# A change to a kernel

A Trainium2 kernel in raw Bass. Each change is traced through the code before it is run; then its result is given, and at the end why.

## The inputs

From the reference program:

~~~python
D_MODEL = 1024
BATCH = 1
SEQ = 256
DEPTH = 2
GRID_W = 64
CTX_LEN = 256
BRANCH_WIDTH = D_MODEL // 2
N_BRANCH = 3
HEAD_DIM = 64
NA_HEADS = BRANCH_WIDTH // HEAD_DIM
NA_KH_MAX = 8
NA_KW = 16
ROPE_THETA = 10000.0
NEG_INF = -1e30
POOL_WINDOWS = (2, 4, 8, 16)
POOL_GROUPS = len(POOL_WINDOWS)
POOL_GROUP_DIM = BRANCH_WIDTH // POOL_GROUPS
HY_ORDER = 2
HY_SHORT = 3
HY_EMB_DIM = 33
HY_FILTER_HIDDEN = 64
HY_MIN_DECAY = math.log(1e-2) / 0.3
HY_MAX_DECAY = math.log(1e-2) / 1.5
N_EXPERTS = 16
N_GROUPS = 4
EXPERTS_PER_GROUP = N_EXPERTS // N_GROUPS
TOP_K = 2
EXPERT_FF = D_MODEL // 2
N_MOD = 6
RMS_EPS = 1e-6
POOL_OFF = 3 * BRANCH_WIDTH
HY_OFF = POOL_OFF + BRANCH_WIDTH
GATE_OFF = HY_OFF + (HY_ORDER + 1) * BRANCH_WIDTH
IN_WIDTH = GATE_OFF + N_BRANCH * D_MODEL
kernel_name = 'hybrid_natten_pool_hyena_moe_dit'
~~~

The reference program's inputs, by name, type and shape:

~~~text
x: float32 [1, 256, 1024]
c: float32 [1, 1024]
ctx: float32 [1, 256, 1024]
c_ctx: float32 [1024]
norm1_g: float32 [2, 1024]
norm2_g: float32 [2, 1024]
w_mod: float32 [2, 1024, 6144]
b_mod: float32 [2, 6144]
w_in: float32 [2, 1024, 6656]
rpb: float32 [2, 8, 15, 31]
pool_w: float32 [2, 4, 128, 128]
pool_scale: float32 [2, 512]
hy_short_w: float32 [2, 3, 1536]
hy_short_b: float32 [2, 1536]
hy_w1: float32 [2, 33, 64]
hy_b1: float32 [2, 64]
hy_freq: float32 [2, 64]
hy_w2: float32 [2, 64, 64]
hy_b2: float32 [2, 64]
hy_w3: float32 [2, 64, 2048]
hy_skip: float32 [2, 2, 512]
w_branch: float32 [2, 3, 512, 1024]
w_out: float32 [2, 1024, 1024]
w_router: float32 [1024, 16]
router_bias: float32 [16]
w_gate_e: float32 [2, 16, 1024, 512]
w_up_e: float32 [2, 16, 1024, 512]
w_down_e: float32 [2, 16, 512, 1024]
final_g: float32 [1024]
~~~

## The kernel

This version passes the check below. Parts that the changes do not touch are left out, as marked.

~~~python
from contextlib import ExitStack
import concourse.bass as bass
from concourse import mybir
P = 128
D = 1024
DK = D // P
SEQ = 256
CTX = 256
NT = SEQ + CTX
DEPTH = 2
BW = D // 2
BK = BW // P
HEADS = 8
DH = 64
GRID = 64
KW = 16
E_N = 16
FF = 512
# ... lines 19 to 24 left out
HY_O = 2
# ... lines 26 to 37 stand in the diff
OUT_C = 4
# ... lines 39 to 44 stand in the diff
C_SB = C_TAP + NTAP * 12
C_SKIP = C_SB + 12
C_FILT = C_SKIP + HY_O * BK
C_N = C_FILT + 3
# ... lines 49 to 53 left out
def build(nc, a, out):
    ctx = ExitStack()
    with ctx:
        def sb(name, shape, dt=F32):
            return ctx.enter_context(nc.sbuf_tensor(name, shape, dt))
        def sem(name):
            return ctx.enter_context(nc.semaphore(name))
        def sems(name, n=DEPTH):
            return [sem(f"{name}{i}") for i in range(n)]
        def both(name):
            return [sem(name)] * DEPTH
        def tcols(l):
            return NT if l == 0 else SEQ
        def streams(l):
            return 2 if l == 0 else 1
        h_rows = [nc.dram_tensor(f"h_rows{l}", [NT, D], F32).ap() for l in range(DEPTH)]
        y_rows = [nc.dram_tensor(f"y_rows{l}", [E_N * tcols(l), D], F32).ap() for l in range(DEPTH)]
# ... lines 71 to 77 stand in the diff
        ident, perm, tri, ones = (square[:, i, :] for i in range(4))
        rope = sb("rope", [P, 2, SEQ])
        colmask = sb("colmask", [P, GRID])
        edge = sb("edge", [P, BK, 16])
        nyq = sb("nyq", [P, 2])
        sel2 = sb("sel2", [P, 2])
        csil = sb("csil", [P, DK, 32])
        slot0 = sb("slot0", [P, E_N])
        tok_id = sb("tok_id", [P, 4])
        par = [sb(f"par{l}", [P, C_N]) for l in range(DEPTH)]
        fin_g = sb("fin_g", [P, DK])
        cc = sb("cc", [P, 3, DK * 2])
        poolw = sb("poolw", [P, BK, P])
        wrt = sb("wrt", [P, DK, E_N])
        rbias = sb("rbias", [P, E_N])
        mods = sb("mods", [P, MOD_T, 2])
# ... lines 94 to 100 stand in the diff
            return mix[:, o:o + n]
        ys = area(0, 6144).rearrange("p (n c t) -> p n c t", n=3, c=BK)
# ... lines 103 to 105 left out
        kT = area(6144, 2048).rearrange("p (c t) -> p c t", c=BK)
        vtok = area(8192, 2048).rearrange("p (j f) -> p j f", j=4)
# ... lines 108 to 114 stand in the diff
        fw1 = area(3328, 64)[0:HY_E, :]
        fw2 = area(3392, 64)[0:HY_H, :]
        fhid = area(3456, 3 * 256).rearrange("p (i t) -> p i t", i=3)
        fpm = area(4352, 2048).rearrange("p (i j c) -> p i j c", i=2, j=2)
        fraw = area(6400, 2048).rearrange("p (i j c) -> p i j c", i=2, j=2)
# ... lines 120 to 127 stand in the diff
        ypool = work[:, 2048:4096].rearrange("p (c t) -> p c t", c=BK)
        zt = work[:, 0:1024].rearrange("p (j c) -> p j c", j=2)
        hy_y = work[:, 1024:3072].rearrange("p (f c) -> p f c", f=4)
        hy_t = work[:, 3072:4096].rearrange("p (i c) -> p i c", i=2)
        qrot = area(14336, 1024).rearrange("p (c t) -> p c t", c=BK)
        krot = area(15360, 1024).rearrange("p (c t) -> p c t", c=BK)
        rtmp = area(16384, 512).rearrange("p (i t) -> p i t", i=2)
        prob = work[:, 0:2048].rearrange("p (u t) -> p u t", u=4)
        bias = work[:, 2048:2048 + 768].rearrange("p (i s j) -> p i s j", i=2, s=6)
        pstat = work[:, 2816:2816 + 32].rearrange("p (u i) -> p u i", u=4)
        pT_s = area(10240, 3072).rearrange("p (i k t) -> p i k t", i=2, k=6)
# ... lines 139 to 148 left out
        hg = area(8192, 2048).rearrange("p (i d) -> p i d", i=2)
        heT = area(10240, 2048).rearrange("p (i k t) -> p i k t", i=2, k=DK)
        hid = area(12288, 1024).rearrange("p (i f) -> p i f", i=2)
# ... lines 152 to 158 stand in the diff
        bank = [ctx.enter_context(nc.psum_tensor(f"bank{i}", [P, 512], F32)) for i in range(8)]
        s_ld = sem("constants_loaded")
# ... lines 161 to 166 stand in the diff
        s_cs = sem("c_silu")
        f_p = both("filter_pe")
        f_d = both("filter_dve")
# ... lines 170 to 174 left out
        n_sq = sem("norm_squares")
        n_mm = sem("norm_sums")
        n_a = sem("norm_mean")
        n_s = sem("norm_root")
        n_x = sem("norm_scaled")
        n_h = sem("norm_modulated")
        j_pe = sems("proj_products")
        j_c = sems("conv_centre")
        j_d = sems("proj_taken_dve")
        j_a = sems("proj_taken_act")
# ... lines 185 to 188 left out
        y_f = sems("spectrum_ready")
        y_m = sems("spectra_multiplied")
        y_i = sems("inverse_ready")
        y_z = sems("z_updated")
        r_pe = both("rope_swapped")
        r_d = both("rope_ready")
        b_ld = [sems(f"bias_loaded{l}_", 2) for l in range(DEPTH)]
        b_fix = sems("bias_masked")
# ... lines 197 to 204 left out
        g_pe = sems("merge_products")
        g_t = sems("gate_tanh")
        g_d = sems("merge_taken")
# ... lines 208 to 257 left out
        def chunk_src(l, i):
# ... lines 259 to 268 left out
            i -= MERGE_C
# ... lines 270 to 275 stand in the diff
        @block.sync
        def _(sp):
            for dst, name in ((cc[:, 0, :], "c_cols"), (dft_f[:], "dft_f"), (square[:], "square"), (xT[:], "x_cols"),
                              (dft_i[:], "dft_i"), (rope[:], "rope"), (colmask[:], "colmask"), (edge[:], "edge"),
                              (nyq[:], "nyq"), (sel2[:], "sel2"), (slot0[:], "slot0"), (tok_id[:], "tok_id"), (par[0][:], "par0"),
                              (par[1][:], "par1"), (fin_g[:], "fin_g"), (wrt[:], "w_router"), (rbias[:], "router_bias")):
                sp.dma_start(dst, a[name]).then_inc(s_ld, 16)
            for l in range(DEPTH):
                base = l * LAYER_C
                if l:
                    sp.wait_ge(z_x[l - 1], 16)
                sp.dma_start(w3s, a["hy_w3"][l]).then_inc(s_ldl[l], 16)
                sp.dma_start(decay, a["decay"]).then_inc(s_ldl[l], 16)
                sp.dma_start(fz, a["filter_in"]).then_inc(s_ldl[l], 16)
                sp.dma_start(fw1, a["hy_w1"][l]).then_inc(s_ldl[l], 16)
# ... lines 291 to 323 stand in the diff
                        put(at + 2 + h, h, wu, s, h, 4)
                    for h in range(2):
                        put(at + 4 + h, 2 + h, wd, s - 1, h, 2)
                with sp.Fori(0, 7) as i:
                    step(2 * i + 1)
# ... lines 329 to 335 stand in the diff
                with sp.If(most > P):
                    with sp.Fori(0, tcols(l) // P - 1) as r:
                        with sp.Fori(0, E_N) as e:
                            b = r * E_N + e
                            gu = [a[n][l].rearrange("e (k p) n -> p e k n", p=P) for n in ("w_gate_e", "w_up_e")]
                            dn = a["w_down_e"][l].rearrange("e (k p) n -> p e k n", p=P)
# ... lines 342 to 352 stand in the diff
            sp.wait_ge(e_c, 4)
            sp.dma_start(out[0, P:2 * P, :], htok[:, 1, :]).then_inc(e_s, 16)
            sp.wait_ge(e_s, 32)
        @block.gpsimd
        def _(pool):
# ... lines 358 to 369 stand in the diff
                pool.dma_start(slot_tok[l].rearrange("(p x) o -> p (x o)", p=P), zero_ids).then_inc(q_zd[l], 16)
# ... lines 371 to 411 left out
                with pool.If(most > P):
                    with pool.Fori(0, (nt - 1) * E_N) as b:
# ... lines 414 to 418 left out
                        pool.dma_start(y_rows[l][bass.ds(b * P + E_N * P, P), :], yb[:, 0, :]).then_inc(v_s[l], 16)
# ... lines 420 to 425 left out
        def _(pe):
            mm = nc.tensor.matmul
            tp = nc.tensor.transpose
            def norm_pe(inst, cols):
                for k in range(DK):
# ... lines 431 to 441 stand in the diff
                        last = mm(bank[5 + g % 2][:, 2 * c:2 * c + 2], mrow[:, g % 2, c * P:(c + 1) * P], sel2[:],
                                  start=True, stop=True)
                    last.then_inc(m_co[l], 1)
                def mod(g):
                    if g >= 2:
                        pe.wait_ge(m_tk[l], 12 * l + g - 1)
                    for h in range(2):
                        slot = (2 * g + h) % RS
                        pe.wait_ge(ring_full[slot], full_at(base + 2 * g + h))
# ... lines 451 to 481 left out
                mm(bank[1][0:HY_H, 0:SEQ], fw2, fhid[0:HY_H, 1, :], start=True, stop=True).then_inc(f_p[l], 1)
# ... lines 483 to 492 left out
                for g in range(6, 12):
# ... lines 494 to 530 stand in the diff
                       ).then_inc(pw_pe[l], 1)
                pe.wait_ge(j_a[l], 16)
# ... lines 533 to 622 left out
                with pe.Fori(0, 3) as n:
# ... lines 624 to 663 stand in the diff
                for j in range(nt):
# ... lines 665 to 687 left out
                xb = base + PRE_C
                pe.wait_ge(t_ev[l], 2 * nt)
                def rows_t(par_, e, owed):
                    for i in range(2):
                        for k in range(4):
                            last = tp(bank[i][:, k * P:(k + 1) * P], hg[:, par_, (4 * i + k) * P:(4 * i + k + 1) * P],
                                      ident)
                            if owed and i + k == 0:
                                last.then_inc(ring_used, 1)
                    last.then_inc(x_tr[l], 1)
                def gate_up(par_, s, idx, slots):
                    pe.wait_ge(x_ha[l], 16 * l + s + 1)
                    pe.wait_ge(x_hd[l], 16 * l + s + 1)
# ... lines 701 to 709 stand in the diff
                    pe.wait_ge(x_hid[l], 16 * l + s + 1)
                    for k in range(FK):
                        last = tp(bank[4][:, k * P:(k + 1) * P], hid[:, par_, k * P:(k + 1) * P], ident)
                        if owed and k == 0:
                            last.then_inc(ring_used, 1)
                    last.then_inc(x_ht[l], 1)
# ... lines 716 to 726 stand in the diff
                        last.then_inc(x_y[l] if h else ring_used, 1)
                def fulls(off):
                    return [full_at(xb + off + i) for i in range(6)]
                for e in range(2):
# ... lines 731 to 735 left out
                    if e == 0:
# ... lines 737 to 743 stand in the diff
                    if more:
                        pe.wait_ge(x_g[l][1 - par_], 16 * ((s + 1) // 2 + 1) if isinstance(s, int) else
# ... lines 746 to 761 left out
                with pe.If(most > P):
                    pe.nop().then_inc(v_done[l], 1)
                    with pe.Fori(0, (nt - 1) * E_N) as b:
# ... lines 765 to 770 left out
                        pe.wait_ge(v_d[l], b * 6 + 2)
# ... lines 772 to 778 stand in the diff
# ... lines 779 to 783 left out
# ... lines 784 to 790 stand in the diff
                        pe.nop().then_inc(v_done[l], 1)
# ... lines 792 to 809 left out
        def _(act):
            A = nc.scalar.activation
            def norm_act(inst, cols, nstream):
# ... lines 813 to 815 left out
                for k in range(DK):
                    if k >= 2:
                        act.wait_ge(n_mm, inst * DK + k - 1)
                    A(sqb[:, k % 2, 0:cols], xT[:, k, 0:cols], ACT.Square).then_inc(n_sq, 1)
                act.wait_ge(n_a, inst + 1)
                A(nrm[:, 1, 0:cols], nrm[:, 0, 0:cols], ACT.Sqrt).then_inc(n_s, 1)
                for k in range(DK):
                    act.wait_ge(n_x, inst * DK + k + 1)
                    if inst == 4:
                        A(hT[:, k, 0:cols], hT[:, k, 0:cols], ACT.Identity, scale=fin_g[:, k:k + 1]).then_inc(n_h, 1)
                        continue
                    w = inst % 2
                    for s in range(nstream):
                        v = hT[:, k, s * SEQ:(s + 1) * SEQ]
# ... lines 830 to 835 stand in the diff
                T = tcols(l)
                S = streams(l)
# ... lines 838 to 861 stand in the diff
                        A(qT[:, g - 16, 0:T], b[:, 0:T], ACT.Copy, scale=DH ** -0.5).then_inc(j_a[l], 1)
                    elif g < 24:
                        A(kT[:, g - 20, :], b[:, :], ACT.Copy).then_inc(j_a[l], 1)
                    else:
                        h, j = divmod(g - 24, 4)
                        A(vtok[:, j, h * 256:(h + 1) * 256], b[:, 0:256], ACT.Copy).then_inc(j_a[l], 1)
# ... lines 868 to 887 left out
                def evac(h):
# ... lines 889 to 901 left out
                    A(qT[p0:p0 + DH, c, 0:T], bank[7][p0:p0 + DH, 0:T], ACT.Copy).then_inc(a_o[l], 1)
                act.wait_ge(y_z[l], 2 * S * BK)
                exps(0)
                for h in range(HEADS):
                    evac(h)
# ... lines 907 to 917 stand in the diff
                A(rt[:, 1, 0:nt * E_N], bank[6][:, 0:nt * E_N], ACT.Exp, scale=-1.0).then_inc(q_ex[l], 1)
# ... lines 919 to 975 left out
        def _(dve):
# ... lines 977 to 982 left out
            def norm_dve(inst, cols):
                dve.wait_ge(n_mm, (inst + 1) * DK)
                V.tensor_scalar(nrm[:, 0, 0:cols], bank[7][:, 0:cols], 1.0 / D, EPS, ALU.mult, ALU.add).then_inc(n_a, 1)
                dve.wait_ge(n_s, inst + 1)
                link(V.reciprocal(nrm[:, 2, 0:cols], nrm[:, 1, 0:cols]))
                link(V.tensor_tensor(nrm[:, 3, 0:cols], nrm[:, 2, 0:cols], nrm[:, 2, 0:cols], ALU.mult))
                link(V.scalar_tensor_tensor(nrm[:, 3, 0:cols], nrm[:, 0, 0:cols], -0.5, nrm[:, 3, 0:cols],
# ... lines 990 to 997 stand in the diff
# ... lines 998 to 1000 left out
            for l in range(DEPTH):
                T = tcols(l)
# ... lines 1003 to 1066 left out
                for g in range(12):
                    dve.wait_ge(j_c[l], g + 1)
                    dst = hv[:, g, 0:T] if g < 4 else hx[:, (g - 4) // 4, g % 4, 0:T]
                    dst = dst.rearrange("p (s t) -> p s t", t=SEQ)
                    src = bank[g % 4][:, 0:T].rearrange("p (s t) -> p s t", t=SEQ)
# ... lines 1072 to 1078 left out
                for c in range(BK):
# ... lines 1080 to 1084 left out
                    src, dst = ps_a, ps_b
                    for i in range(c):
# ... lines 1087 to 1090 left out
                        src, dst = dst, src
# ... lines 1092 to 1102 left out
                for o in range(HY_O):
                    for s in range(S):
                        if n:
                            dve.wait_ge(y_i[l], BK * n)
                        for h in range(2):
# ... lines 1108 to 1120 left out
                            last.then_inc(y_m[l], 1)
                            dve.wait_ge(y_m[l], 2 * n + h + 1)
                        for c in range(BK):
# ... lines 1124 to 1128 left out
                            V.tensor_tensor(z, hy_t[:, 0, 0:SEQ], hx[:, o, c, s * SEQ:(s + 1) * SEQ], ALU.mult
                                            ).then_inc(y_z[l], 1)
                            dve.wait_ge(y_z[l], BK * n + c + 1)
                        n += 1
                for i, (src, dst) in enumerate(((qT, qrot), (kT, krot))):
                    for c in range(BK):
                        u = i * BK + c
                        dve.wait_ge(r_pe[l], 8 * l + u + 1)
                        link(V.tensor_tensor(rtmp[:, 0, :], bank[6 + u % 2][:, 0:SEQ], rope[:, 1, :], ALU.mult))
                        link(V.tensor_tensor(rtmp[:, 1, :], src[:, c, 0:SEQ], rope[:, 0, :], ALU.mult))
                        V.tensor_tensor(dst[:, c, :], rtmp[:, 0, :], rtmp[:, 1, :], ALU.add).then_inc(r_d[l], 1)
                        dve.wait_ge(r_d[l], 8 * l + u + 1)
                units = units_of[l]
                U = len(units)
                def maxes(h):
                    dve.wait_ge(b_ld[l][h % 2], 16 * (h // 2 + 1))
                    v = bias[:, h % 2]
                    V.tensor_tensor(v, v, colmask[:].unsqueeze(1).to_broadcast([P, 6, GRID]), ALU.add
                                    ).then_inc(b_fix[l], 1)
                    dve.wait_ge(b_fix[l], h + 1)
                    for i, (x, s) in enumerate(units):
                        dve.wait_ge(a_sc[l], h * U + i + 1)
# ... lines 1151 to 1173 left out
                V.memset(merged, 0.0).then_inc(g_d[l], 2)
                dve.wait_ge(g_d[l], 2)
                with dve.Fori(0, 3) as n:
                    for m in range(DK):
                        dve.wait_ge(g_t[l], n * DK + (m + 1))
                        dve.wait_ge(g_pe[l], n * (2 * DK) + (2 * m + 2))
                        dve.wait_ge(g_d[l], n * DK + (m + 2))
                        V.scalar_tensor_tensor(mtmp[:, 0:T], gate_t[:, m % 2, 0:T], 1.0, bank[2 + m % 2][:, 0:T],
                                               ALU.add, ALU.mult).then_inc(dve_c, 1)
                        dve.wait_ge(dve_c, n * DK + (chain[0] + m + 1))
# ... lines 1184 to 1189 stand in the diff
                        v = xT[:, m, s * SEQ:(s + 1) * SEQ]
# ... lines 1191 to 1323 left out
def shape_constants():
# ... lines 1325 to 1355 left out
    idx = np.arange(P) % 32
# ... lines 1357 to 1360 left out
    c["colmask"] = np.tile(np.where(ok, 0.0, -1e30), (2, 1))
    edge = np.ones((BK, 16))
# ... lines 1363 to 1380 left out
def kernel(x, c, ctx, c_ctx, norm1_g, norm2_g, w_mod, b_mod, w_in, rpb, pool_w, pool_scale,
# ... lines 1382 to 1386 left out
    def cols(v):
# ... lines 1388 to 1403 left out
    r, q, slot, k = np.ix_(range(2), range(GRID), range(6), range(GRID))
# ... lines 1405 to 1422 left out
~~~

## The check

Each version is built for the chip and then run in the instruction-level simulator with its race detector on. The run must end, and the outputs must be finite and agree with the reference within bounds. A version can fail by a data race, a semaphore race, a deadlock, NaN or inf, wrong values, a read of memory that it has not written, or a refusal by the build. The simulator fills memory that was never written with NaN and refuses most reads of bytes that still belong to an earlier tile. The race detector takes semaphore waits and drains, with what follows from them, as order. Queue order serves between TensorE's matmuls and transposes, except in the row-tile case below; on another engine it does not order a compute instruction's write after an earlier compute instruction's read, whatever the distance. It also counts as data races, when nothing orders them, two engines on one PSUM bank and 32-partition quadrant, reads included; two matmuls from different row tiles of one tiling mode into one bank and quadrant; and two Pool instructions in which different Q7 cores both read or both write the same 16 partitions, the cores being counted from each operand's start partition. A wait on an engine's compute instruction covers its earlier compute instructions. Most reads of SBUF or PSUM bytes last written under another tensor's name are refused, padding included.

## Change 1, to the kernel above

~~~diff
--- before.py
+++ after.py
@@ -26,12 +26,15 @@
 EPS = 1e-6
 RPB_W = 2 * KW - 1
 F32 = mybir.dt.float32
+F32R = mybir.dt.float32r
 U32 = mybir.dt.uint32
 ALU = mybir.AluOpType
 ACT = mybir.ActivationFunctionType
 AX = mybir.AxisListType
-RS = 6
+RS = 3
 RW = 2048
+WS = 4
+AHEAD = 2
 MOD_C = 24
 IN_C = 14
 MERGE_C = 18
@@ -39,6 +42,8 @@
 PRE_C = MOD_C + IN_C + MERGE_C + OUT_C
 EXP_C = 6 * E_N
 LAYER_C = PRE_C + EXP_C
+HALVES = 2 * (IN_C + 2 * MERGE_C // 3 + OUT_C)
+DIRECT_C = LAYER_C - HALVES // 2
 C_G1, C_G2, C_BMOD = 0, 8, 16
 C_PS = C_BMOD + MOD_T
 C_TAP = C_PS + BK
@@ -71,7 +76,10 @@
         slot_tok = [nc.dram_tensor(f"slot_tok{l}", [E_N * NT, 1], F32).ap() for l in range(DEPTH)]
         ring = sb("ring", [P, RS, RW])
         xT = sb("xT", [P, DK, NT])
-        hT = sb("hT", [P, DK, NT])
+        h_hi = sb("h_hi", [P, DK, NT], F32R)
+        h_lo = sb("h_lo", [P, DK, NT], F32R)
+        w_hi = sb("w_hi", [P, WS, DK, P], F32R)
+        w_lo = sb("w_lo", [P, WS, DK, P], F32R)
         dft_f = sb("dft_f", [P, 2, 512])
         dft_i = sb("dft_i", [P, 4, SEQ])
         square = sb("square", [P, 4, P])
@@ -94,7 +102,7 @@
         gs = sb("gs", [P, 2, DK, 2])
         half_gate = sb("half_gate", [P, DK, 2])
         small = sb("small", [P, 16])
-        MIX = 26624
+        MIX = 22528
         mix = sb("mix", [P, MIX])
         def area(o, n):
             assert o + n <= MIX
@@ -108,7 +116,8 @@
         hx = area(10240, 4096).rearrange("p (o c t) -> p o c t", o=2, c=BK)
         spec = area(14336, 4096).rearrange("p (o f c) -> p o f c", o=2, f=4)
         work = area(18432, 4096)
-        merged = area(22528, 4096).rearrange("p (k t) -> p k t", k=DK)
+        merged = area(6144, 4096).rearrange("p (k t) -> p k t", k=DK)
+        hT = area(10240, 4096).rearrange("p (k t) -> p k t", k=DK)
         w3s = area(0, 2048)[0:HY_H, :]
         decay = area(2048, 1024).rearrange("p (j c) -> p j c", j=2)
         fz = area(3072, 256)[0:HY_E, :]
@@ -120,8 +129,8 @@
         fabs_ = area(8448, 1024).rearrange("p (j c) -> p j c", j=2)
         fnorm = area(9472, 512)
         mrow = area(10240, 1024).rearrange("p (i c) -> p i c", i=2)
-        sqb = area(22528, 1024).rearrange("p (i t) -> p i t", i=2)
-        nrm = area(22528 + 1024, 2048).rearrange("p (i t) -> p i t", i=4)
+        sqb = area(18432, 1024).rearrange("p (i t) -> p i t", i=2)
+        nrm = area(18432 + 1024, 2048).rearrange("p (i t) -> p i t", i=4)
         up = work[:, 0:2 * POOL_L].rearrange("p (s t) -> p s t", s=2)
         ps_a = work[:, 576:576 + 2 * POOL_L].rearrange("p (s t) -> p s t", s=2)
         ps_b = work[:, 1152:1152 + 2 * POOL_L].rearrange("p (s t) -> p s t", s=2)
@@ -152,7 +161,7 @@
         thb = area(13312, 1024).rearrange("p (i f) -> p i f", i=2)
         hidT = area(14336, 1024).rearrange("p (i k t) -> p i k t", i=2, k=FK)
         yb = area(15360, 2048).rearrange("p (i d) -> p i d", i=2)
-        over_w = area(17408, 8192).rearrange("p (i x) -> p i x", i=2)
+        over_w = [area(0, 4096), area(17408, 4096)]
         over_idx = sb("over_idx", [P, 1], U32)
         fa = area(0, 4096).rearrange("p (j d) -> p j d", j=4)
         fb = area(8192, 4096).rearrange("p (j d) -> p j d", j=4)
@@ -161,6 +170,11 @@
         s_ldl = sems("layer_params_loaded")
         ring_full = [sem(f"ring_full{i}") for i in range(RS)]
         ring_used = sem("ring_used")
+        w_h = sem("weight_half_leading")
+        w_l = sem("weight_half_split")
+        w_u = sem("weight_half_used")
+        h_h = sem("operand_leading")
+        h_l = sem("operand_split")
         dve_c = sem("dve_chain")
         act_c = sem("act_chain")
         s_ce = sem("c_exp")
@@ -270,6 +284,13 @@
             return a["w_out"][l].rearrange("(k p) n -> p k n", p=P)[:, :, i * 256:(i + 1) * 256], 8
         def rview(slot, k):
             return ring[:, slot, :].rearrange("p (k n) -> p k n", k=k)
+        def merge_chunk(m):
+            n, r = divmod(m, DK)
+            return 6 * n + 3 * (r // 4) + 2 * (r % 4 // 2)
+        split_c = [MOD_C <= i < PRE_C and not (MOD_C + IN_C <= i < PRE_C - OUT_C and (i - MOD_C - IN_C) % 3 == 1)
+                   for i in range(LAYER_C)]
+        halves_to = [2 * sum(split_c[:i + 1]) for i in range(LAYER_C)]
+        direct_to = [i + 1 - sum(split_c[:i + 1]) for i in range(LAYER_C)]
         def full_at(idx):
             return 16 * (idx // RS + 1)
         block = ctx.enter_context(nc.Block())
@@ -291,33 +312,41 @@
                 sp.dma_start(fw2, a["hy_w2"][l]).then_inc(s_ldl[l], 16)
                 sp.dma_start(poolw[:], a["pool_w"][l].rearrange("g c d -> c g d")).then_inc(s_ldl[l], 16)
                 wm = a["w_mod"][l].rearrange("(h k p) (g n) -> p h k g n", p=P, h=2, n=512)
-                if l == 0:
-                    for j in range(RS):
-                        sp.dma_start(rview(j, 4), wm[:, j % 2, :, j // 2, :]).then_inc(ring_full[j], 16)
-                with sp.Fori(1 if l == 0 else 0, MOD_C // RS) as i:
-                    for j in range(RS):
-                        sp.wait_ge(ring_used, i * RS + (base + j + 1 - RS))
-                        sp.dma_start(rview(j, 4), wm[:, j % 2, :, bass.ds(i * (RS // 2) + j // 2, 1), :]
-                                     ).then_inc(ring_full[j], 16)
+                def slot_free(c):
+                    if c >= RS and split_c[c - RS]:
+                        sp.wait_ge(w_l, l * HALVES + halves_to[c - RS])
+                    elif l or c >= RS:
+                        sp.wait_ge(ring_used, l * DIRECT_C + (direct_to[c - RS] if c >= RS else c + 1 - RS))
+                for j in range(2 * RS):
+                    slot_free(j)
+                    sp.dma_start(rview(j % RS, 4), wm[:, j % 2, :, j // 2, :]).then_inc(ring_full[j % RS], 16)
+                with sp.Fori(1, MOD_C // (2 * RS)) as i:
+                    for j in range(2 * RS):
+                        sp.wait_ge(ring_used, i * (2 * RS) + (l * DIRECT_C + j + 1 - RS))
+                        sp.dma_start(rview(j % RS, 4), wm[:, j % 2, :, bass.ds(i * RS + j // 2, 1), :]
+                                     ).then_inc(ring_full[j % RS], 16)
                 for i in range(PRE_C - MOD_C):
                     src, k = chunk_src(l, i)
                     idx = base + MOD_C + i
-                    sp.wait_ge(ring_used, idx - RS + 1)
+                    slot_free(MOD_C + i)
                     sp.dma_start(rview(idx % RS, k), src).then_inc(ring_full[idx % RS], 16)
                 wg = a["w_gate_e"][l].rearrange("e (h k p) n -> p e h k n", p=P, h=2)
                 wu = a["w_up_e"][l].rearrange("e (h k p) n -> p e h k n", p=P, h=2)
                 wd = a["w_down_e"][l].rearrange("e (h k p) n -> p e h k n", p=P, h=2)
-                def put(idx, slot, w, e, h, k):
-                    sp.wait_ge(ring_used, idx - RS + 1)
-                    sp.dma_start(rview(slot, k), w[:, bass.ds(e, 1), h].rearrange("p e k n -> p (e k) n")
-                                 ).then_inc(ring_full[slot], 16)
-                xb = base + PRE_C
+                xd = l * DIRECT_C + direct_to[PRE_C - 1]
+                def put(c, slot, w, e, h, k):
+                    if isinstance(c, int) and c < RS:
+                        slot_free(PRE_C + c)
+                    else:
+                        sp.wait_ge(ring_used, c + (xd - RS + 1))
+                    sp.dma_start(rview(slot % RS, k), w[:, bass.ds(e, 1), h].rearrange("p e k n -> p (e k) n")
+                                 ).then_inc(ring_full[slot % RS], 16)
                 for h in range(2):
-                    put(xb + h, h, wg, 0, h, 4)
+                    put(h, h, wg, 0, h, 4)
                 for h in range(2):
-                    put(xb + 2 + h, 2 + h, wu, 0, h, 4)
+                    put(2 + h, 2 + h, wu, 0, h, 4)
                 def step(s):
-                    at = s * 6 + (xb - 2)
+                    at = s * 6 - 2
                     for h in range(2):
                         put(at + h, 4 + h, wg, s, h, 4)
                     for h in range(2):
@@ -329,7 +358,7 @@
                     step(2 * i + 2)
                 step(15)
                 for h in range(2):
-                    put(xb + 94 + h, 4 + h, wd, E_N - 1, h, 2)
+                    put(EXP_C - 2 + h, 4 + h, wd, E_N - 1, h, 2)
                 sp.wait_ge(q_ix[l], l + 1)
                 most = sp.value_load(cnt_u[0:1, 0:1], min_val=0, max_val=NT)
                 sp.wait_ge(x_hd[l], 16 * l + 1)
@@ -342,11 +371,11 @@
                             sp.wait_ge(x_y[l], 16 * l + 16)
                             sp.wait_ge(v_done[l], b + 1)
                             for i in range(2):
-                                sp.dma_start(over_w[:, i, :].rearrange("p (k n) -> p k n", k=8),
+                                sp.dma_start(over_w[i].rearrange("p (k n) -> p k n", k=8),
                                              gu[i][:, bass.ds(e, 1)].rearrange("p e k n -> p (e k) n")
                                              ).then_inc(v_w[l], 16)
                             sp.wait_ge(v_pe[l], b * 4 + 2)
-                            sp.dma_start(over_w[:, 0, :].rearrange("p (k n) -> p k n", k=4),
+                            sp.dma_start(over_w[0].rearrange("p (k n) -> p k n", k=4),
                                          dn[:, bass.ds(e, 1)].rearrange("p e k n -> p (e k) n")).then_inc(v_wd[l], 16)
             sp.wait_ge(e_c, 2)
             sp.dma_start(out[0, 0:P, :], htok[:, 0, :]).then_inc(e_s, 16)
@@ -358,12 +387,25 @@
             for l in range(DEPTH):
                 T = tcols(l)
                 nt = T // P
+                def trail(q, slot, x, raw):
+                    pool.wait_ge(w_h, q + 1)
+                    pool.tensor_tensor(w_lo[:, slot], rview(raw, 8)[:, :, x * P:(x + 1) * P],
+                                       w_hi[:, slot].bitcast(F32), ALU.subtract).then_inc(w_l, 1)
+                q0 = l * HALVES
+                for q in range(2 * IN_C + AHEAD):
+                    trail(q0 + q, q % WS, q % 2, (MOD_C + q // 2) % RS)
                 for h in range(HEADS):
                     if h >= 2:
                         pool.wait_ge(a_mx[l], len(units_of[l]) * (h - 1))
                     else:
                         pool.wait_ge(y_z[l], 2 * streams(l) * BK)
                     pool.dma_start(bias[:, h % 2], a["rpb_win"][l, h]).then_inc(b_ld[l][h % 2], 16)
+                m0 = 2 * IN_C
+                with pool.Fori(0, 3) as n:
+                    for m in range(AHEAD, DK + AHEAD):
+                        trail(n * DK + (q0 + m0 + m), m % WS, m % 2, (MOD_C + IN_C + merge_chunk(m)) % RS)
+                for m in range(AHEAD, DK):
+                    trail(q0 + m0 + 3 * DK + m, m % WS, m % 2, (MOD_C + IN_C + MERGE_C + m // 2) % RS)
                 pool.wait_ge(o_d[l], 8 * streams(l))
                 pool.memset(zero_ids, 0.0).then_inc(q_z[l], 1)
                 pool.wait_ge(q_z[l], l + 1)
@@ -431,11 +473,20 @@
                     pe.wait_ge(n_sq, inst * DK + k + 1)
                     mm(bank[7][:, 0:cols], ones, sqb[:, k % 2, 0:cols], start=k == 0, stop=k == DK - 1
                        ).then_inc(n_mm, 1)
+            def mm3(dst, stat, mov, start, stop):
+                first = mm(dst, stat[0], mov[0], start=start, stop=False)
+                mm(dst, stat[1], mov[0], start=False, stop=False)
+                return first, mm(dst, stat[0], mov[1], start=False, stop=stop)
             pe.wait_ge(s_ld, 16 * 17)
             for l in range(DEPTH):
                 T = tcols(l)
                 S = streams(l)
                 base = l * LAYER_C
+                q0 = l * HALVES
+                def w_part(slot, k):
+                    return w_hi[:, slot, k, :], w_lo[:, slot, k, :]
+                def h_part(k, c0, c1):
+                    return h_hi[:, k, c0:c1], h_lo[:, k, c0:c1]
                 def mod_columns(g):
                     pe.wait_ge(m_ev[l], 12 * l + g + 1)
                     for c in range(4):
@@ -494,37 +545,36 @@
                     mod(g)
                 mod_columns(11)
                 norm_pe(2 * l, NT)
-                pe.wait_ge(n_h, (2 * l + 1) * DK)
                 g = 0
-                for i in range(IN_C):
-                    idx = base + MOD_C + i
-                    slot = idx % RS
-                    pe.wait_ge(ring_full[slot], full_at(idx))
-                    w = rview(slot, 8)
-                    if i < 12:
-                        cols = NT if i >= 10 else T
-                        for x in range(2):
-                            if g >= 4:
-                                pe.wait_ge(j_d[l] if g - 4 < 16 else j_a[l], g - 3 if g - 4 < 16 else g - 19)
-                            for k in range(DK):
-                                last = mm(bank[g % 4][:, 0:cols], w[:, k, x * P:(x + 1) * P], hT[:, k, 0:cols],
-                                          start=k == 0, stop=k == DK - 1)
-                                if i and x + k == 0:
-                                    last.then_inc(ring_used, 1)
-                            last.then_inc(j_pe[l], 1)
-                            g += 1
-                    else:
-                        for j in range(4):
-                            pe.wait_ge(j_a[l], g - 19)
-                            for k in range(DK):
-                                last = mm(bank[g % 4][:, 0:256], hT[:, k, j * P:(j + 1) * P], w[:, k, :],
-                                          start=k == 0, stop=k == DK - 1)
-                                if j + k == 0:
-                                    last.then_inc(ring_used, 1)
-                            last.then_inc(j_pe[l], 1)
-                            g += 1
+                for i in range(12):
+                    cols = NT if i >= 10 else T
+                    for x in range(2):
+                        pe.wait_ge(w_l, q0 + g + 1)
+                        if g >= 4:
+                            pe.wait_ge(j_d[l] if g - 4 < 16 else j_a[l], g - 3 if g - 4 < 16 else g - 19)
+                        for k in range(DK):
+                            if g == 0:
+                                pe.wait_ge(h_l, 2 * DK * l + k + 1)
+                            first, last = mm3(bank[g % 4][:, 0:cols], w_part(g % WS, k), h_part(k, 0, cols),
+                                              k == 0, k == DK - 1)
+                            if g and k == 0:
+                                first.then_inc(w_u, 1)
+                        last.then_inc(j_pe[l], 1)
+                        g += 1
+                for i in range(2):
+                    pe.wait_ge(w_l, q0 + 24 + 2 * i + 2)
+                    for j in range(4):
+                        pe.wait_ge(j_a[l], g - 19)
+                        for k in range(DK):
+                            w = [v[:, 2 * i:2 * i + 2, k, :] for v in (w_hi, w_lo)]
+                            first, last = mm3(bank[g % 4][:, 0:256].rearrange("p (x n) -> p x n", x=2),
+                                              h_part(k, j * P, (j + 1) * P), w, k == 0, k == DK - 1)
+                            if j + k == 0:
+                                first.then_inc(w_u, 2 if i else 1)
+                        last.then_inc(j_pe[l], 1)
+                        g += 1
                 pe.wait_ge(j_pe[l], g)
-                pe.nop().then_inc(ring_used, 1)
+                pe.nop().then_inc(w_u, 2)
                 pe.wait_ge(j_d[l], 16)
                 for c in range(BK):
                     mm(bank[4 + c][:, 0:T], poolw[:, c, :], ypool[:, c, 0:T], start=True, stop=True
@@ -624,40 +674,39 @@
                     for m in range(DK):
                         h, r = divmod(m, 4)
                         b_at = base + MOD_C + IN_C + 3 * h + 1
-                        g_at = b_at - 1 + 2 * (r // 2)
-                        bslot, gslot = b_at % RS, g_at % RS
+                        bslot = b_at % RS
+                        pe.wait_ge(w_l, n * DK + (q0 + 2 * IN_C + m + 1))
                         if r == 0:
-                            pe.wait_ge(ring_full[bslot], n * 16 + full_at(b_at))
-                        if r % 2 == 0:
-                            pe.wait_ge(ring_full[gslot], n * 16 + full_at(g_at))
+                            pe.wait_ge(ring_full[bslot], n * (16 * 6 // RS) + full_at(b_at))
                         pe.wait_ge(g_d[l], n * DK + (m + 1))
                         for k in range(DK):
-                            last = mm(bank[m % 2][:, 0:T], rview(gslot, 8)[:, k, (r % 2) * P:(r % 2 + 1) * P],
-                                      hT[:, k, 0:T], start=k == 0, stop=k == DK - 1)
-                            if k == 0 and m and r % 2 == 0:
-                                last.then_inc(ring_used, 1 if r else 2)
+                            first, last = mm3(bank[m % 2][:, 0:T], w_part(m % WS, k), h_part(k, 0, T),
+                                              k == 0, k == DK - 1)
+                            if k == 0 and r == 0 and m:
+                                first.then_inc(ring_used, 1)
                         last.then_inc(g_pe[l], 1)
                         for k in range(BK):
                             last = mm(bank[2 + m % 2][:, 0:T], rview(bslot, 4)[:, k, r * P:(r + 1) * P],
                                       ys[:, bass.ds(n, 1), k, 0:T], start=k == 0, stop=k == BK - 1)
+                            if k == 0:
+                                last.then_inc(w_u, 1)
                         last.then_inc(g_pe[l], 1)
                     pe.wait_ge(g_pe[l], n * (2 * DK) + (2 * DK))
-                    pe.nop().then_inc(ring_used, 2)
-                pe.wait_ge(g_d[l], 3 * DK + 2)
+                    pe.nop().then_inc(ring_used, 1)
                 for m in range(DK):
-                    idx = base + PRE_C - OUT_C + m // 2
-                    if m % 2 == 0:
-                        pe.wait_ge(ring_full[idx % RS], full_at(idx))
+                    pe.wait_ge(w_l, q0 + 2 * IN_C + 3 * DK + m + 1)
                     if m >= 2:
                         pe.wait_ge(o_d[l], S * (m - 1))
                     for k in range(DK):
-                        last = mm(bank[m % 2][:, 0:T], rview(idx % RS, 8)[:, k, (m % 2) * P:(m % 2 + 1) * P],
-                                  merged[:, k, 0:T], start=k == 0, stop=k == DK - 1)
-                        if k == 0 and m and m % 2 == 0:
-                            last.then_inc(ring_used, 1)
+                        if m == 0:
+                            pe.wait_ge(h_l, 2 * DK * l + DK + k + 1)
+                        first, last = mm3(bank[m % 2][:, 0:T], w_part(m % WS, k), h_part(k, 0, T),
+                                          k == 0, k == DK - 1)
+                        if k == 0 and m:
+                            first.then_inc(w_u, 1)
                     last.then_inc(o_pe[l], 1)
                 pe.wait_ge(o_pe[l], DK)
-                pe.nop().then_inc(ring_used, 1)
+                pe.nop().then_inc(w_u, 1)
                 norm_pe(2 * l + 1, T)
                 pe.wait_ge(n_h, (2 * l + 2) * DK)
                 nt = T // P
@@ -701,9 +750,9 @@
                     for w in range(2):
                         for h in range(2):
                             c = 2 * w + h
-                            pe.wait_ge(ring_full[slots[c]], idx[c])
+                            pe.wait_ge(ring_full[slots[c] % RS], idx[c])
                             for k in range(4):
-                                last = mm(bank[2 + w][:], heT[:, par_, 4 * h + k, :], rview(slots[c], 4)[:, k, :],
+                                last = mm(bank[2 + w][:], heT[:, par_, 4 * h + k, :], rview(slots[c] % RS, 4)[:, k, :],
                                           start=h + k == 0, stop=h == 1 and k == 3)
                             last.then_inc(ring_used if c < 3 else x_gu[l], 1)
                 def hidden_t(par_, s, owed):
@@ -716,11 +765,11 @@
                 def down(par_, s, idx, slots, owed):
                     pe.wait_ge(x_hte[l], 16 * l + s + 1)
                     for h in range(2):
-                        pe.wait_ge(ring_full[slots[h]], idx[h])
+                        pe.wait_ge(ring_full[slots[h] % RS], idx[h])
                         for k in range(2):
                             for x in range(2):
                                 last = mm(bank[5 + x][:], hidT[:, par_, 2 * h + k, :],
-                                          rview(slots[h], 2)[:, k, x * 512:(x + 1) * 512],
+                                          rview(slots[h] % RS, 2)[:, k, x * 512:(x + 1) * 512],
                                           start=h + k == 0, stop=h + k == 2)
                                 if owed and h + k + x == 0:
                                     last.then_inc(ring_used, 1)
@@ -737,7 +786,7 @@
                         gate_up(0, 0, fulls(0)[0:4], (0, 1, 2, 3))
                         pe.wait_ge(x_gu[l], 16 * l + 1)
                 def step(par_, s, i, off, more):
-                    f = [i * 32 + v for v in fulls(off)]
+                    f = [i * (16 * 12 // RS) + v for v in fulls(off)]
                     hidden_t(1 - par_, s - 1, False)
                     gate_up(par_, s, f[0:4], (4, 5, 0, 1))
                     down(1 - par_, s - 1, f[4:6], (2, 3), True)
@@ -772,7 +821,7 @@
                         pe.wait_ge(v_w[l], b * 32 + 32)
                         for i in range(2):
                             for k in range(DK):
-                                last = mm(bank[2 + i][:], heT[:, 0, k, :], over_w[:, i, k * FF:(k + 1) * FF],
+                                last = mm(bank[2 + i][:], heT[:, 0, k, :], over_w[i][:, k * FF:(k + 1) * FF],
                                           start=k == 0, stop=k == DK - 1)
                         last.then_inc(v_pe[l], 1)
                         pe.wait_ge(v_d[l], b * 6 + 4)
@@ -784,7 +833,7 @@
                         for i in range(2):
                             for k in range(FK):
                                 last = mm(bank[5 + i][:], hidT[:, 0, k, :],
-                                          over_w[:, 0, k * D + i * 512:k * D + (i + 1) * 512],
+                                          over_w[0][:, k * D + i * 512:k * D + (i + 1) * 512],
                                           start=k == 0, stop=k == FK - 1)
                         last.then_inc(v_pe[l], 1)
                         pe.wait_ge(v_pe[l], b * 4 + 4)
@@ -830,6 +879,9 @@
                         last = A(v, v, ACT.Identity, scale=gs[:, w, k, s:s + 1],
                                  bias=mods[:, 3 * w * DK + k, s:s + 1])
                     last.then_inc(n_h, 1)
+                    if w == 0:
+                        act.wait_ge(n_h, inst * DK + k + 1)
+                        A(h_hi[:, k, :], hT[:, k, :], ACT.Copy).then_inc(h_h, 1)
             act.wait_ge(s_ld, 16 * 17)
             A(cc[:, 1, :], cc[:, 0, :], ACT.Exp, scale=-1.0).then_inc(s_ce, 1)
             for l in range(DEPTH):
@@ -838,24 +890,43 @@
                 base = l * LAYER_C
                 pc = par[l]
                 def mod_rows(g):
-                    act.wait_ge(ring_used, base + 2 * g + 2)
+                    act.wait_ge(ring_used, l * DIRECT_C + 2 * g + 2)
                     if g >= 2:
                         act.wait_ge(m_co[l], 12 * l + g - 1)
                     A(mrow[:, g % 2, :], bank[5 + g % 2][:, :], ACT.Copy).then_inc(m_ev[l], 1)
+                q0 = l * HALVES
+                def lead(q, slot, x, raw, full):
+                    act.wait_ge(ring_full[raw], full)
+                    if not isinstance(q, int) or q >= WS:
+                        act.wait_ge(w_u, q - (WS - 1))
+                    A(w_hi[:, slot], rview(raw, 8)[:, :, x * P:(x + 1) * P], ACT.Copy).then_inc(w_h, 1)
+                def lead_in(q):
+                    at = base + MOD_C + q // 2
+                    lead(q0 + q, q % WS, q % 2, at % RS, full_at(at))
                 for i in range(2):
                     act.wait_ge(f_d[l], 6 * l + 1 + i)
                     A(fhid[0:HY_H, 1 + i, :], fhid[0:HY_H, 0, :], ACT.Sin).then_inc(f_a[l], 1)
                     mod_rows(i)
                 for g in range(2, 12):
                     mod_rows(g)
+                for q in range(AHEAD):
+                    lead_in(q)
                 act.wait_ge(m_d[l], l + 1)
                 norm_act(2 * l, NT, 2)
                 for g in range(12):
+                    lead_in(g + AHEAD)
                     act.wait_ge(j_pe[l], g + 1)
                     dst = hv[:, g, 0:T] if g < 4 else hx[:, (g - 4) // 4, g % 4, 0:T]
                     A(dst, bank[g % 4][:, 0:T], ACT.Identity, scale=pc[:, C_TAP + 12 + g:C_TAP + 13 + g],
                       bias=pc[:, C_SB + g:C_SB + g + 1]).then_inc(j_c[l], 1)
+                for g in range(12, 16):
+                    lead_in(g + AHEAD)
                 for g in range(16, 32):
+                    if g < 24:
+                        lead_in(g + AHEAD)
+                    elif g % 4 == 0:
+                        for x in range(2):
+                            lead_in(26 + (g - 24) // 2 + x)
                     act.wait_ge(j_pe[l], g + 1)
                     b = bank[g % 4]
                     if g < 20:
@@ -907,11 +978,22 @@
                     if h + 1 < HEADS:
                         exps(h + 1)
                 act.wait_ge(a_tr[l], HEADS * (U // 2))
+                at0 = base + MOD_C + IN_C
                 with act.Fori(0, 3) as n:
                     for m in range(DK):
+                        q = m + AHEAD
+                        at = at0 + merge_chunk(q)
+                        lead(n * DK + (q0 + 2 * IN_C + q), q % WS, q % 2, at % RS, n * (16 * 6 // RS) + full_at(at))
                         act.wait_ge(g_pe[l], n * (2 * DK) + (2 * m + 1))
                         act.wait_ge(g_d[l], n * DK + (m + 1))
                         A(gate_t[:, m % 2, 0:T], bank[m % 2][:, 0:T], ACT.Tanh, scale=0.5).then_inc(g_t[l], 1)
+                act.wait_ge(g_pe[l], 3 * 2 * DK - 1)
+                for k in range(DK):
+                    act.wait_ge(g_d[l], 2 + 2 * DK + k + 1)
+                    A(h_hi[:, k, 0:T], merged[:, k, 0:T], ACT.Copy).then_inc(h_h, 1)
+                for m in range(AHEAD, DK):
+                    at = base + PRE_C - OUT_C + m // 2
+                    lead(q0 + 2 * IN_C + 3 * DK + m, m % WS, m % 2, at % RS, full_at(at))
                 norm_act(2 * l + 1, T, S)
                 nt = T // P
                 act.wait_ge(q_lg[l], l + 1)
@@ -990,8 +1072,17 @@
                                             ALU.mult, ALU.mult))
                 link(V.scalar_tensor_tensor(nrm[:, 1, 0:cols], nrm[:, 3, 0:cols], 1.5, nrm[:, 2, 0:cols],
                                             ALU.add, ALU.mult))
-                for k in range(DK):
-                    V.tensor_tensor(hT[:, k, 0:cols], xT[:, k, 0:cols], nrm[:, 1, 0:cols], ALU.mult).then_inc(n_x, 1)
+                lag = 2 if inst in (0, 2) else 0
+                for k in range(DK + lag):
+                    if k < DK:
+                        V.tensor_tensor(hT[:, k, 0:cols], xT[:, k, 0:cols], nrm[:, 1, 0:cols], ALU.mult
+                                        ).then_inc(n_x, 1)
+                    if lag and k >= lag:
+                        trail_h(k - lag, 8 * inst, hT, cols)
+            def trail_h(k, before, src, cols):
+                dve.wait_ge(h_h, before + k + 1)
+                V.tensor_tensor(h_lo[:, k, 0:cols], src[:, k, 0:cols], h_hi[:, k, 0:cols].bitcast(F32), ALU.subtract
+                                ).then_inc(h_l, 1)
             dve.wait_ge(s_ce, 1)
             link(V.tensor_scalar(cc[:, 2, :], cc[:, 1, :], 1.0, None, ALU.add))
             link(V.reciprocal(cc[:, 1, :], cc[:, 2, :]))
@@ -1184,6 +1275,8 @@
                         V.tensor_tensor(merged[:, m, 0:T], merged[:, m, 0:T], mtmp[:, 0:T], ALU.add
                                         ).then_inc(g_d[l], 1)
                 chain[0] += 3 * DK
+                for k in range(DK):
+                    trail_h(k, 2 * DK * l + DK, merged, T)
                 for m in range(DK):
                     dve.wait_ge(o_pe[l], m + 1)
                     for s in range(S):
~~~

### Trace

1. Hunks in order.
- Constants: `RS` 6→3, new `WS = 4`, `AHEAD = 2`, `HALVES`, `DIRECT_C`, dtype `F32R`.
- Buffers: `h_hi`, `h_lo`, `w_hi`, `w_lo` added. `hT` moves to mix 10240, `merged` to 6144, `sqb`/`nrm` to 18432. `MIX` shrinks to 22528, and `over_w` becomes two areas, 0 and 17408.
- Semaphores `w_h`, `w_l`, `w_u`, `h_h`, `h_l`. Helpers `merge_chunk`, `split_c`, `halves_to`, `direct_to`.
- Sync: `slot_free`, mod loop by 2*RS, `put` with `c` and `% RS`.
- Pool: `trail` loops subtracting into `w_lo`.
- PE: `mm3`; projections, merge and output on halves; expert slots `% RS`; `over_w[i]`.
- ACT: `h_hi` copies, `lead` calls, merged copy.
- DVE: `trail_h` with a lag of 2, and again after the merge.

2. Constants. `HALVES` = 2*(14+12+4) = 60. `LAYER_C` = 60+96 = 156, so `DIRECT_C` = 156-30 = 126 = 24 mod + 6 branch + 96 expert chunks. 156 and 24 are both multiples of 3, and 60, 28 and 52 are multiples of 4, so local slot numbers match absolute ones in both layers.

3. Mod ring. Is a slot overwritten too early? For c=3, `slot_free` asks `ring_used` ≥ direct_to[0] = 1. In the Fori at i=1, j=0 (c=6) it asks 6+1-3 = 4, so chunk 3 is used. The last trip, i=3, j=5 (c=23), asks 21. Group index `i * RS + j // 2` gives 3 at i=1 and 11 at the end. These values agree with two chunks per group.

4. `h_hi`/`h_lo`. ACT copies `h_hi[:, k]` after `act.wait_ge(n_h, inst * DK + k + 1)`, and DVE subtracts after `h_h`. Each layer adds 16 to `h_h`: 8 from the norm, 8 from merged. Inst 2 starts from 8*2 = 16, which matches. With the lag, DVE at k=2 asks for the `h_h` of k=0, which needs only `n_x` 1, so there is no cycle. `hx` shares bytes with `hT`. ACT writes `hx` from g=4 after `j_pe`, and PE asked for all eight `h_l` at g=0, so the reads of `hT` are over by then.

5. Projection halves. `w_u` rises by 1 at the first matmul of g=1..23, giving 23; then 24 at g=24, 26 at g=28, and 28 by the nop. `lead_in` for q=4 asks 1, q=25 asks 22, and q=28, 29 ask 25, 26 while ACT is at g=28. PE starts g=28 after `j_a` ≥ 9, already met, and `w_l` ≥ 28, whose leads 26 and 27 were made at g=24. ACT does not block PE here. The slots 2i and 2i+1 read by `mm3` are those of q = 24..27.

6. Legality. `w_hi[...].bitcast(F32)` is read by Pool from SBUF, and every new elementwise operand is in SBUF, so no GPSIMD access to PSUM appears. Each half-product group writes one bank: 512 fp32 at most, or 2x128 for V. The start flag is only on the first of the 24 products.

7. Merge, chunk order. `merge_chunk(m)` for m=0..7 gives 0,0,2,2,3,3,5,5; for m=8 it gives 6, and for m=24 it gives 18, the first output chunk. Branch chunks are 1 and 4 of each six. In layer 0 the absolute chunks are 38 gate, 39 branch, 40 gate, 41 gate, 42 branch, 43 gate. With RS = 3 both 39 and 42 fall in slot 0; with RS = 6 they had slots 3 and 0.

8. Who frees slot 0 for chunk 42? `slot_free(42)` looks at 39. `split_c[39]` is false, since (39-38) % 3 == 1. It therefore asks `ring_used` ≥ direct_to[39] = 40 - 15 = 25. The mod phase brought it to 24, the value ACT asks of it with `2 * g + 2` at g=11. The projection no longer increments `ring_used`; its increments became `w_u`.

9. When does PE give the 25th? The printed line is `if k == 0 and r == 0 and m: first.then_inc(ring_used, 1)`. For m=1,2,3, r is not 0. At m=4, r=0, so the first gate matmul of m=4 gives it. What stands before that matmul on the same queue?
`if r == 0: pe.wait_ge(ring_full[bslot], n * (16 * 6 // RS) + full_at(b_at))`.
At m=4, h=1 and `b_at` = 42, `bslot` = 0, and the value is 16*(42//3+1) = 240.

10. What is `ring_full[0]` then? Chunks 0,3,...,39 are 14 loads, so 224. It reaches 240 only when the DMA of chunk 42 lands. Sync holds that DMA until `ring_used` ≥ 25, and PE gives 25 only after `ring_full[0]` ≥ 240. The two waits form a cycle. Could another increment break it? The other merge-phase one is `pe.nop().then_inc(ring_used, 1)` after m=7, later on the same PE queue. Expert increments are later still. ACT and Pool increment `w_h` and `w_l`, never `ring_used`. The cycle closes at n=0, m=4 of layer 0, on every schedule.

11. Can PE reach m=4? Half 4 comes from chunk 41, slot 2. Sync frees it by `w_l` of chunk 38, whose halves are led at g=28. Half 5 is the same chunk. ACT leads q=4 at its m=2 after `w_u` ≥ 29, given at PE's branch matmul of m=0. So m=0..3 complete and PE stops at m=4. ACT at m=4 also stops on chunk 43, which Sync queues after 42.

12. Remaining places. Output: `w_u` and `w_l` reach 60 per layer, consistent. Expert slots 4,5,0,1,2,3 taken mod 3 match chunks 6s-2 onward, and 12 chunks over 3 slots give 64 per trip, as written.
The new `merged` at 6144..10240 covers `kT` and `vtok`. `V.memset(merged, 0.0)` gained no wait against PE's last attention reads. The DVE lines just before it (1151 to 1173) are left out, so whether DVE follows the last head cannot be told.

13. Weighing. The memset over `vtok` is a possible data race that would be met a little earlier, but it rests on unseen lines. The cycle between Sync's `ring_used` ≥ 25 and PE's `ring_full[0]` ≥ 240 is closed by printed lines alone and holds on every schedule. The forecast is that the run stops in layer 0's merge with Sync, PE, ACT, Pool and DVE waiting on each other.

Verdict before the run: it deadlocks (chance of passing: 3 in 100).

### Result

The version was refused by the build.

~~~text
AssertionError: ran out of SBUF while allocating tensor mix (dt.float32[128, 22528]); need 90112B, have 87840B (base=141504, top=229344)
  line 1513, in kernel: build(nc, aps, out)
  line 106, in build: mix = sb("mix", [P, MIX])
  line 63, in sb: return ctx.enter_context(nc.sbuf_tensor(name, shape, dt))
~~~

## Trying a fix

The message says `mix` needs 90112 B with 87840 B left: 2272 B short. `ring` gives back 24576 B and `mix` 16384 B, but the four half buffers take 65536 B and only the old 16384 B `hT` goes: 8192 B more in all. Tensors after `mix` need room too, so the full 8192 B must return. One ring slot is exactly that; `RS = 2` keeps every half buffer. Step 9's late branch release must move as well: with two slots even the gate chunk of m=4 waits for it, so PE must release after m=3 and m=7. The memset of `merged`, moved onto `vtok`, likely also races with the last head's reads; ACT's next half, led after the last `evac`, can order it.

~~~diff
--- before.py
+++ after.py
@@ -32,5 +32,5 @@
 ACT = mybir.ActivationFunctionType
 AX = mybir.AxisListType
-RS = 3
+RS = 2
 RW = 2048
 WS = 4
@@ -683,6 +683,4 @@
                             first, last = mm3(bank[m % 2][:, 0:T], w_part(m % WS, k), h_part(k, 0, T),
                                               k == 0, k == DK - 1)
-                            if k == 0 and r == 0 and m:
-                                first.then_inc(ring_used, 1)
                         last.then_inc(g_pe[l], 1)
                         for k in range(BK):
@@ -692,6 +690,7 @@
                                 last.then_inc(w_u, 1)
                         last.then_inc(g_pe[l], 1)
-                    pe.wait_ge(g_pe[l], n * (2 * DK) + (2 * DK))
-                    pe.nop().then_inc(ring_used, 1)
+                        if r == 3:
+                            pe.wait_ge(g_pe[l], n * (2 * DK) + (2 * m + 2))
+                            pe.nop().then_inc(ring_used, 1)
                 for m in range(DK):
                     pe.wait_ge(w_l, q0 + 2 * IN_C + 3 * DK + m + 1)
@@ -1263,4 +1262,5 @@
                         maxes(h + 1)
                 dve.wait_ge(a_o[l], HEADS)
+                dve.wait_ge(w_h, l * HALVES + 2 * IN_C + AHEAD + 1)
                 V.memset(merged, 0.0).then_inc(g_d[l], 2)
                 dve.wait_ge(g_d[l], 2)
~~~

`mix` now starts at 133312 and ends at 223424, where it ended before the change. Chunk counts 24, 60 and 156 stay even, so slots and counts hold; a merge trip adds 48. PE passes m=3 needing only `g_d` 4 and half 3, so chunk 41 can load. The half that DVE awaits needs no `g_d`. Risks are unseen expert releases with two slots, other overlaps of the moved `hT` or `nrm`, and accuracy of the split products. Chance of passing: 62 in 100.

The patched version passed the check.

The run confirms that one ring slot's 8192 B cures the space fault for the check; the patched version was not run on a chip. "so the full 8192 B must return" is false: 2272 B plus the tensors after `mix` suffice, and 8192 B is only a safe bound. No run tested the branch release or the memset wait alone. "likely also races with the last head's reads" goes too far. The patch's own context prints `dve.wait_ge(a_o[l], HEADS)` before the memset, and `evac` raises `a_o` on the copy of each head's result out of `bank[7]`. If `evac` waits for PE's products first, in lines left out, the memset already follows those reads and the added `w_h` wait orders nothing new there. The third slot and its prefetch depth are given up.

## Why change 1 failed

The rule is the allocator's: every tensor alive in the kernel must fit below the top of SBUF, and those still to come after `mix` count as well. `build` holds all of them open in one `ExitStack`, so nothing that it allocates there makes room for a later one, and only areas inside `mix` share bytes.

By the same sizes the earlier kernel also ended `mix` at 223424, leaving 5920 B under the top. That room held `over_idx` and whatever the left-out lines allocate, and the change's growth exceeds it.

On a chip. The build refuses this version, so no program exists and nothing reaches a chip.

The trace in hindsight. Step 1 listed the new buffers and no later step summed them; step 6 tested only engines and banks. That the space fits was assumed. The printed sizes suffice. `ring`, `xT`, the four halves and the small tensors up to `small`, leaving out `par` and `mods` whose widths are not printed, make 123520 B; with `mix` that is 213632 B. The Trainium skill's SBUF page leaves 224-16 = 208 KiB, 212992 B. The sum exceeds it before `par` and `mods` are counted.

The cycle of steps 8 to 10 stands on recount. No run shows it alone, since the build stopped first and the patched version moved the release in the same patch. Step 13's error was to rank a run-time fault first without clearing the build. The memset doubt of step 12 now rests only on the left-out waits inside `evac`, since the wait on `a_o` was already there.

To carry over. When a change adds or enlarges SBUF tensors, even if it shrinks others, net the bytes per partition and total the printed SBUF tensors against about 208 KiB before tracing any semaphore.
